# First-phase rebalancing: the split of the first full weight unit and the modulated-norm values move between GpSimd, ScalarE and VectorE

A Trainium2 kernel in raw Bass, reviewed for correctness before it was run.

## The reference

~~~python
import jax, jax.numpy as jnp
from jax import lax
import numpy as np
import math
D_MODEL = 1024
BATCH = 1
SEQ = 512
DEPTH = 1
CHUNK = 64
EPS = 1e-6
N_BRANCH = 2
CONV_DIM = D_MODEL
CONV_WIDTH = 3
SSM_EXPAND = 2
D_SSM = SSM_EXPAND * D_MODEL
SSM_HEAD_DIM = 64
SSM_HEADS = D_SSM // SSM_HEAD_DIM
SSM_GROUPS = 8
SSM_STATE = 128
SSM_CONV_WIDTH = 4
SSM_CONV_DIM = D_SSM + 2 * SSM_GROUPS * SSM_STATE
DT_MIN = 1e-3
DT_MAX = 1e-1
D_FF = 4 * D_MODEL
N_MOD = 6
def proj_sizes():
    return (N_BRANCH * D_MODEL,
            CONV_DIM, CONV_DIM, CONV_DIM,
            D_SSM,
            SSM_CONV_DIM,
            SSM_HEADS)
def rms_norm(x, w):
    xf = x.astype(jnp.float32)
    y = xf * lax.rsqrt(jnp.mean(xf * xf, axis=-1, keepdims=True) + EPS)
    return (y * w.astype(jnp.float32)).astype(x.dtype)
def causal_depthwise_conv(x, w):
    k = w.shape[0]
    return lax.conv_general_dilated(
        x, w[:, None, :].astype(x.dtype), window_strides=(1,), padding=((k - 1, 0),),
        dimension_numbers=('NWC', 'WIO', 'NWC'), feature_group_count=x.shape[-1])
def ssd_scan(x, a, b, c):
    bsz, seqlen, h, p = x.shape
    g, n = b.shape[-2:]
    r = h // g
    nc = seqlen // CHUNK
    def to_chunks(t):
        return jnp.moveaxis(t.reshape(bsz, nc, CHUNK, *t.shape[2:]), 1, 0)
    xs = (to_chunks(x.reshape(bsz, seqlen, g, r, p)),
          to_chunks(a.reshape(bsz, seqlen, g, r)),
          to_chunks(b), to_chunks(c))
    tril = jnp.tril(jnp.ones((CHUNK, CHUNK), dtype=bool))[None, :, :, None, None]
    def step(state, inp):
        xq, aq, bq, cq = inp
        a_cum = jnp.cumsum(aq, axis=1)
        seg = a_cum[:, :, None] - a_cum[:, None, :]
        decay = jnp.exp(jnp.where(tril, seg, -jnp.inf))
        scores = jnp.einsum('btgn,bsgn->btsg', cq, bq)
        y_diag = jnp.einsum('btsg,btsgr,bsgrp->btgrp', scores, decay, xq)
        y_off = jnp.einsum('btgn,bgrpn->btgrp', cq, state) * jnp.exp(a_cum)[..., None]
        to_end = jnp.exp(a_cum[:, -1:] - a_cum)
        new_state = (state * jnp.exp(a_cum[:, -1])[..., None, None]
                     + jnp.einsum('bsgn,bsgr,bsgrp->bgrpn', bq, to_end, xq))
        return new_state, y_diag + y_off
    state0 = jnp.zeros((bsz, g, r, p, n), jnp.float32)
    _, y = lax.scan(step, state0, xs)
    return jnp.moveaxis(y, 0, 1).reshape(bsz, seqlen, h, p)
def mixer_sublayer(u, w_in, conv_w, ssm_conv_w, ssm_conv_b, dt_bias, a_log, d_skip,
                   ssm_norm_w, w_conv_out, w_ssm_out, w_o):
    bsz, seqlen, _ = u.shape
    proj = u @ w_in
    split_at = [int(v) for v in np.cumsum(proj_sizes())[:-1]]
    gl, cb, cc, cx, z, xbc, dt = jnp.split(proj, split_at, axis=-1)
    y_conv = cb * causal_depthwise_conv(cc * cx, conv_w)
    p_conv = y_conv @ w_conv_out
    xbc = jax.nn.silu(causal_depthwise_conv(xbc, ssm_conv_w) + ssm_conv_b.astype(xbc.dtype))
    xbc = xbc.astype(jnp.float32)
    xs, bs, cs = jnp.split(xbc, [D_SSM, D_SSM + SSM_GROUPS * SSM_STATE], axis=-1)
    xs = xs.reshape(bsz, seqlen, SSM_HEADS, SSM_HEAD_DIM)
    bs = bs.reshape(bsz, seqlen, SSM_GROUPS, SSM_STATE)
    cs = cs.reshape(bsz, seqlen, SSM_GROUPS, SSM_STATE)
    dt = jax.nn.softplus(dt.astype(jnp.float32) + dt_bias.astype(jnp.float32))
    a = -jnp.exp(a_log.astype(jnp.float32))
    y = ssd_scan(xs * dt[..., None], dt * a, bs, cs)
    y = y + d_skip.astype(jnp.float32)[:, None] * xs
    y = y.reshape(bsz, seqlen, D_SSM) * jax.nn.silu(z.astype(jnp.float32))
    yg = y.reshape(bsz, seqlen, SSM_GROUPS, D_SSM // SSM_GROUPS)
    yg = yg * lax.rsqrt(jnp.mean(yg * yg, axis=-1, keepdims=True) + EPS)
    y = (yg.reshape(bsz, seqlen, D_SSM) * ssm_norm_w.astype(jnp.float32)).astype(u.dtype)
    p_ssm = y @ w_ssm_out
    g_conv, g_ssm = jnp.split(jax.nn.sigmoid(gl), 2, axis=-1)
    merged = g_conv * p_conv + g_ssm * p_ssm
    return merged @ w_o
def first_inputs(seed: int = 0) -> dict:
    key = jax.random.key(seed)
    ks = jax.random.split(key, 24)
    d_proj = sum(proj_sizes())
    f32 = jnp.float32
    def nrm(k, shape, scale):
        return jax.random.normal(k, shape, f32) * scale
    dt0 = jnp.exp(jax.random.uniform(ks[10], (DEPTH, SSM_HEADS), f32,
                                     np.log(DT_MIN), np.log(DT_MAX)))
    dt_bias = dt0 + jnp.log(-jnp.expm1(-dt0))
    return {
        "x": nrm(ks[0], (BATCH, SEQ, D_MODEL), 1.0),
        "c": nrm(ks[1], (BATCH, D_MODEL), 1.0),
        "w_ada": nrm(ks[2], (DEPTH, D_MODEL, N_MOD * D_MODEL), 0.5 * D_MODEL ** -0.5),
        "b_ada": nrm(ks[3], (DEPTH, N_MOD * D_MODEL), 0.02),
        "ln1": 1.0 + nrm(ks[4], (DEPTH, D_MODEL), 0.1),
        "ln2": 1.0 + nrm(ks[5], (DEPTH, D_MODEL), 0.1),
        "w_in": nrm(ks[6], (DEPTH, D_MODEL, d_proj), D_MODEL ** -0.5),
        "conv_w": nrm(ks[7], (DEPTH, CONV_WIDTH, CONV_DIM), CONV_WIDTH ** -0.5),
        "ssm_conv_w": nrm(ks[8], (DEPTH, SSM_CONV_WIDTH, SSM_CONV_DIM), SSM_CONV_WIDTH ** -0.5),
        "ssm_conv_b": nrm(ks[9], (DEPTH, SSM_CONV_DIM), 0.01),
        "dt_bias": dt_bias,
        "a_log": jnp.log(jax.random.uniform(ks[11], (DEPTH, SSM_HEADS), f32, 1.0, 16.0)),
        "d_skip": 1.0 + nrm(ks[12], (DEPTH, SSM_HEADS), 0.1),
        "ssm_norm_w": 1.0 + nrm(ks[13], (DEPTH, D_SSM), 0.1),
        "w_conv_out": nrm(ks[14], (DEPTH, CONV_DIM, D_MODEL), CONV_DIM ** -0.5),
        "w_ssm_out": nrm(ks[15], (DEPTH, D_SSM, D_MODEL), D_SSM ** -0.5),
        "w_o": nrm(ks[16], (DEPTH, D_MODEL, D_MODEL), D_MODEL ** -0.5),
        "w_up": nrm(ks[17], (DEPTH, D_MODEL, D_FF), D_MODEL ** -0.5),
        "w_down": nrm(ks[18], (DEPTH, D_FF, D_MODEL), D_FF ** -0.5),
        "final_norm": 1.0 + nrm(ks[19], (D_MODEL,), 0.1),
    }
def first_block(x, c, w_ada, b_ada, ln1, ln2, w_in, conv_w, ssm_conv_w, ssm_conv_b,
              dt_bias, a_log, d_skip, ssm_norm_w, w_conv_out, w_ssm_out, w_o,
              w_up, w_down, final_norm):
    bsz = x.shape[0]
    c_act = jax.nn.silu(c)
    for i in range(DEPTH):
        mod = (c_act @ w_ada[i] + b_ada[i]).reshape(bsz, N_MOD, D_MODEL)[:, :, None, :]
        shift1, scale1, gate1 = mod[:, 0], mod[:, 1], mod[:, 2]
        shift2, scale2, gate2 = mod[:, 3], mod[:, 4], mod[:, 5]
        u = rms_norm(x, ln1[i]) * (1.0 + scale1) + shift1
        mix = mixer_sublayer(u, w_in[i], conv_w[i], ssm_conv_w[i], ssm_conv_b[i], dt_bias[i],
                             a_log[i], d_skip[i], ssm_norm_w[i], w_conv_out[i],
                             w_ssm_out[i], w_o[i])
        x = x + gate1 * mix
        u2 = rms_norm(x, ln2[i]) * (1.0 + scale2) + shift2
        hid = jnp.square(jax.nn.relu(u2 @ w_up[i]))
        x = x + gate2 * (hid @ w_down[i])
    return rms_norm(x, final_norm)
N_HEADS_A = 8
HEAD_DIM_A = 64
N_IDX_HEADS = 16
IDX_DIM = 64
TOPK_MAX = 256
N_HEADS_B = 8
QK_NOPE_DIM = 64
QK_ROPE_DIM = 32
V_DIM_B = 64
Q_LORA = 384
KV_LORA = 256
D_MIX = N_HEADS_A * HEAD_DIM_A + N_HEADS_B * V_DIM_B
D_FF_2 = 2816
ROPE_THETA = 10000.0
Q_BLOCK = 128
PROJ_SIZES = (
    N_HEADS_A * HEAD_DIM_A,
    HEAD_DIM_A,
    HEAD_DIM_A,
    N_IDX_HEADS * IDX_DIM,
    IDX_DIM,
    N_IDX_HEADS,
    Q_LORA,
    KV_LORA,
    QK_ROPE_DIM,
)
D_PROJ = sum(PROJ_SIZES)
def rmsnorm(x, g):
    xf = x.astype(jnp.float32)
    y = xf * lax.rsqrt(jnp.mean(xf * xf, axis=-1, keepdims=True) + EPS)
    return (y * g.astype(jnp.float32)).astype(x.dtype)
def swiglu(x, w_gate, w_up, w_down):
    return (jax.nn.silu(x @ w_gate) * (x @ w_up)) @ w_down
def rope_tables(seq_len, dim):
    pos = jnp.arange(seq_len, dtype=jnp.float32)
    inv_freq = ROPE_THETA ** (-jnp.arange(0, dim, 2, dtype=jnp.float32) / dim)
    ang = pos[:, None] * inv_freq[None, :]
    return jnp.cos(ang), jnp.sin(ang)
def apply_rope(x, cos, sin):
    shape = (cos.shape[0],) + (1,) * (x.ndim - 3) + (cos.shape[1],)
    c = cos.reshape(shape)
    s = sin.reshape(shape)
    xf = x.astype(jnp.float32)
    x1, x2 = jnp.split(xf, 2, axis=-1)
    return jnp.concatenate([x1 * c - x2 * s, x1 * s + x2 * c], axis=-1).astype(x.dtype)
def block_slice(a, start):
    return lax.dynamic_slice_in_dim(a, start, Q_BLOCK, axis=1)
def dsa_sparse_attention(q, k, v, q_idx, k_idx, w_idx):
    B, T = q.shape[0], q.shape[1]
    top_k = min(TOPK_MAX, T // 4)
    n_blocks = T // Q_BLOCK
    key_pos = jnp.arange(T)
    scale = HEAD_DIM_A ** -0.5
    idx_scale = (N_IDX_HEADS * IDX_DIM) ** -0.5
    def one_block(i):
        s0 = i * Q_BLOCK
        qb = block_slice(q, s0)
        qib = block_slice(q_idx, s0)
        wb = block_slice(w_idx, s0).astype(jnp.float32) * idx_scale
        qpos = s0 + jnp.arange(Q_BLOCK)
        causal = key_pos[None, :] <= qpos[:, None]
        idx_logits = jnp.einsum('bqhd,bsd->bqhs', qib, k_idx).astype(jnp.float32)
        score = jnp.einsum('bqh,bqhs->bqs', wb, jax.nn.relu(idx_logits))
        score = jnp.where(causal[None], score, -jnp.inf)
        _, sel = lax.top_k(score, top_k)
        valid = sel <= qpos[None, :, None]
        kg = jax.vmap(lambda kb, ib: kb[ib])(k, sel)
        vg = jax.vmap(lambda vb, ib: vb[ib])(v, sel)
        att = jnp.einsum('bqhd,bqkd->bqhk', qb, kg).astype(jnp.float32) * scale
        att = jnp.where(valid[:, :, None, :], att, -jnp.inf)
        p = jax.nn.softmax(att, axis=-1)
        return jnp.einsum('bqhk,bqkd->bqhd', p.astype(vg.dtype), vg)
    out = lax.map(one_block, jnp.arange(n_blocks))
    return jnp.moveaxis(out, 0, 1).reshape(B, T, N_HEADS_A * HEAD_DIM_A)
def mla_attention(c_q, c_kv, k_rope, g_q_lat, g_kv_lat, w_uq, w_ukv, cos_b, sin_b):
    B, T = c_q.shape[0], c_q.shape[1]
    n_blocks = T // Q_BLOCK
    key_pos = jnp.arange(T)
    scale = (QK_NOPE_DIM + QK_ROPE_DIM) ** -0.5
    q = (rmsnorm(c_q, g_q_lat) @ w_uq).reshape(B, T, N_HEADS_B, QK_NOPE_DIM + QK_ROPE_DIM)
    q_nope, q_pe = q[..., :QK_NOPE_DIM], q[..., QK_NOPE_DIM:]
    q_pe = apply_rope(q_pe, cos_b, sin_b)
    kv = (rmsnorm(c_kv, g_kv_lat) @ w_ukv).reshape(B, T, N_HEADS_B, QK_NOPE_DIM + V_DIM_B)
    k_nope, v = kv[..., :QK_NOPE_DIM], kv[..., QK_NOPE_DIM:]
    k_pe = apply_rope(k_rope, cos_b, sin_b)
    def one_block(i):
        s0 = i * Q_BLOCK
        qn = block_slice(q_nope, s0)
        qp = block_slice(q_pe, s0)
        qpos = s0 + jnp.arange(Q_BLOCK)
        causal = key_pos[None, :] <= qpos[:, None]
        s = (jnp.einsum('bqhd,bshd->bhqs', qn, k_nope)
             + jnp.einsum('bqhr,bsr->bhqs', qp, k_pe)).astype(jnp.float32) * scale
        s = jnp.where(causal[None, None], s, -jnp.inf)
        p = jax.nn.softmax(s, axis=-1)
        return jnp.einsum('bhqs,bshd->bqhd', p.astype(v.dtype), v)
    out = lax.map(one_block, jnp.arange(n_blocks))
    return jnp.moveaxis(out, 0, 1).reshape(B, T, N_HEADS_B * V_DIM_B)
def second_inputs(seed: int = 0) -> dict:
    key = jax.random.key(seed)
    ks = jax.random.split(key, 20)
    def w(k, shape, fan_in):
        return jax.random.normal(k, shape, jnp.float32) * (fan_in ** -0.5)
    def gain(k, shape):
        return 1.0 + 0.1 * jax.random.normal(k, shape, jnp.float32)
    L = DEPTH
    return {
        "x": jax.random.normal(ks[0], (BATCH, SEQ, D_MODEL), jnp.float32),
        "g_ffn1": gain(ks[1], (L, D_MODEL)),
        "w1_gate": w(ks[2], (L, D_MODEL, D_FF_2), D_MODEL),
        "w1_up": w(ks[3], (L, D_MODEL, D_FF_2), D_MODEL),
        "w1_down": w(ks[4], (L, D_FF_2, D_MODEL), D_FF_2),
        "g_mix": gain(ks[5], (L, D_MODEL)),
        "w_in": w(ks[6], (L, D_MODEL, D_PROJ), D_MODEL),
        "g_q_lat": gain(ks[7], (L, Q_LORA)),
        "g_kv_lat": gain(ks[8], (L, KV_LORA)),
        "w_uq": w(ks[9], (L, Q_LORA, N_HEADS_B * (QK_NOPE_DIM + QK_ROPE_DIM)), Q_LORA),
        "w_ukv": w(ks[10], (L, KV_LORA, N_HEADS_B * (QK_NOPE_DIM + V_DIM_B)), KV_LORA),
        "w_out": w(ks[11], (L, D_MIX, D_MODEL), D_MIX),
        "g_ffn2": gain(ks[12], (L, D_MODEL)),
        "w2_gate": w(ks[13], (L, D_MODEL, D_FF_2), D_MODEL),
        "w2_up": w(ks[14], (L, D_MODEL, D_FF_2), D_MODEL),
        "w2_down": w(ks[15], (L, D_FF_2, D_MODEL), D_FF_2),
        "g_final": gain(ks[16], (D_MODEL,)),
    }
def second_block(x, g_ffn1, w1_gate, w1_up, w1_down, g_mix, w_in, g_q_lat, g_kv_lat,
              w_uq, w_ukv, w_out, g_ffn2, w2_gate, w2_up, w2_down, g_final):
    B, T, _ = x.shape
    cos_a, sin_a = rope_tables(T, HEAD_DIM_A)
    cos_i, sin_i = rope_tables(T, IDX_DIM)
    cos_b, sin_b = rope_tables(T, QK_ROPE_DIM)
    split_points = [int(v) for v in np.cumsum(PROJ_SIZES)[:-1]]
    for l in range(DEPTH):
        x = x + 0.5 * swiglu(rmsnorm(x, g_ffn1[l]), w1_gate[l], w1_up[l], w1_down[l])
        h = rmsnorm(x, g_mix[l])
        p = h @ w_in[l]
        qa, ka, va, qi, ki, wi, cq, ckv, kr = jnp.split(p, split_points, axis=-1)
        qa = apply_rope(qa.reshape(B, T, N_HEADS_A, HEAD_DIM_A), cos_a, sin_a)
        ka = apply_rope(ka, cos_a, sin_a)
        qi = apply_rope(qi.reshape(B, T, N_IDX_HEADS, IDX_DIM), cos_i, sin_i)
        ki = apply_rope(ki, cos_i, sin_i)
        out_a = dsa_sparse_attention(qa, ka, va, qi, ki, wi)
        out_b = mla_attention(cq, ckv, kr, g_q_lat[l], g_kv_lat[l], w_uq[l], w_ukv[l], cos_b, sin_b)
        x = x + jnp.concatenate([out_a, out_b], axis=-1) @ w_out[l]
        x = x + 0.5 * swiglu(rmsnorm(x, g_ffn2[l]), w2_gate[l], w2_up[l], w2_down[l])
    return rmsnorm(x, g_final)
def setup_inputs(seed=0):
    out = dict(first_inputs(seed))
    for name, value in second_inputs(seed + 1).items():
        if name != "x":
            out[name + "_2"] = value
    return out
def reference(
    x, c, w_ada, b_ada, ln1, ln2, w_in, conv_w, ssm_conv_w, ssm_conv_b, dt_bias, a_log, d_skip,
    ssm_norm_w, w_conv_out, w_ssm_out, w_o, w_up, w_down, final_norm, g_ffn1_2, w1_gate_2,
    w1_up_2, w1_down_2, g_mix_2, w_in_2, g_q_lat_2, g_kv_lat_2, w_uq_2, w_ukv_2, w_out_2,
    g_ffn2_2, w2_gate_2, w2_up_2, w2_down_2, g_final_2,
):
    x = first_block(
        x, c, w_ada, b_ada, ln1, ln2, w_in, conv_w, ssm_conv_w, ssm_conv_b, dt_bias, a_log,
        d_skip, ssm_norm_w, w_conv_out, w_ssm_out, w_o, w_up, w_down, final_norm,
    )
    return second_block(
        x, g_ffn1_2, w1_gate_2, w1_up_2, w1_down_2, g_mix_2, w_in_2, g_q_lat_2, g_kv_lat_2,
        w_uq_2, w_ukv_2, w_out_2, g_ffn2_2, w2_gate_2, w2_up_2, w2_down_2, g_final_2,
    )
_drawn_inputs = setup_inputs
def setup_inputs(seed=0):
    import zlib
    import numpy as np
    out = dict(_drawn_inputs(seed))
    spreads = {}
    factors = {'ssm_conv_b': 8.0,
     'd_skip': 4.972,
     'g_q_lat_2': 5.78,
     'g_kv_lat_2': 3.131,
     'g_ffn2_2': 3.033}
    for name, (base, spread) in spreads.items():
        noise = np.random.default_rng([zlib.crc32(name.encode()), seed]).standard_normal(out[name].shape)
        drawn = base * np.exp(spread * noise) if base else spread * noise
        out[name] = __import__('jax').numpy.asarray(drawn.astype(out[name].dtype))
    for name, factor in factors.items():
        out[name] = (out[name] * factor).astype(out[name].dtype)
    return out
~~~

## The kernel before

This version passed the check below.

Parts that the change does not touch are left out, as marked.

~~~python
from contextlib import ExitStack, contextmanager
import numpy as np
import concourse.bass as bass
from concourse import mybir
F32 = mybir.dt.float32
F32R = mybir.dt.float32r
ALU = mybir.AluOpType
ACT = mybir.ActivationFunctionType
AX_X = mybir.AxisListType.X
P = 128
T = 512
TB = T // P
D = 1024
KB = D // P
UC = 256
UNIT = KB * UC
EPS = 1e-6
NEG = -1e30
TAKEN = -3e38
HEADS, HEAD_DIM = 32, 64
D_SSM = HEADS * HEAD_DIM
GROUPS, STATE = 8, 128
RH = HEADS // GROUPS
GW = RH * HEAD_DIM
CONV_BLOCKS = (D_SSM + 2 * GROUPS * STATE) // P
XB = D_SSM // P
C_GL, C_CB, C_CC, C_CX, C_Z = 0, 2 * D, 3 * D, 4 * D, 5 * D
C_X = C_Z + D_SSM
C_B = C_X + D_SSM
C_C = C_B + GROUPS * STATE
C_DT = C_C + GROUPS * STATE
D_FF = 4 * D
D_FF_2 = 2816
NH, HD = 8, 64
IDX_HEADS = 16
TOPK = 128
ROPE = 32
QH = HD + ROPE
LATB = 5
C_KA, C_QI, C_KI, C_LAT, C_KR = 512, 640, 1664, 1744, 2384
M_VA, M_KI, M_WI, M_KR, M_W = 64, 128, 192, 208, 240
TILES_START = KB
TILES_SCAN = TILES_START + 1 + GROUPS * (6 + 8) + 8
TILES_BEFORE_UP = TILES_SCAN + 8 + 16 + 16 + 8
TILES_BEFORE_MIX2 = TILES_SCAN + 8 + 16 + 16 + 8 + 64 + 68
VECS, VROWS = 24, 77
PAD = 12
HALVES = (slice(0, T // 2), slice(T // 2, T))
OPS_BEFORE_OUT = KB + 2 * GROUPS + 2 * KB
XREADY_END = 8 + 8 + 32 + 8 + 24 + 8 + 24 + 8
NLAT, NALL = 32, 64
STEPS = NALL + 6
B_TURN, B_FIRST, B_EVERY = {32: 4, 33: 5, 34: 6, 37: 7}, 39, 3
SPLIT_B, SPLIT_A_HIGH, SPLIT_A_LOW = 35, 50, 52
A_TURN = {46: 0, 54: 1, 62: 2}
POOL_OF_FOUR = LATB + 2 + 4 * (2 + 12) + 3 * 4
SOFF = {1: 0, 2: 256, 3: 640}
def pool_bank(n):
    return n % 4 if n < POOL_OF_FOUR else n % 2
def score_part(n):
    return n // 6, n % 2, n % 3 + 1
def item(i):
    if i < NLAT:
        h, q = divmod(i, TB)
    else:
        q, h = divmod(i - NLAT, NH)
    return h, q, (q + 1) * P
class Tally:
    def __init__(self, name):
        self.name, self.base, self.per, self.i, self.local = name, 0, 0, None, 0
    def add(self, n=1):
        self.local += n
    def now(self, more=0):
        v = self.base + self.local + more
        return v + self.per * self.i if self.i is not None and self.per else v
class Tallies:
    def __init__(self):
        self.all = {}
    def __getitem__(self, name):
        if name not in self.all:
            self.all[name] = Tally(name)
        return self.all[name]
@contextmanager
def turns(eng, n, tallies, per):
# ... lines 85 to 92 left out
    for t in tallies.all.values():
        t.base, t.local, t.i, t.per = t.base + t.per * n, 0, None, 0
def r32(ap):
    return ap.bitcast(F32)
def build(nc, a, out):
    ctx = ExitStack()
    with ctx:
        def sem(name):
            return ctx.enter_context(nc.semaphore(name))
        def fixed(name, shape, dt=F32):
            return ctx.enter_context(nc.sbuf_tensor(name, shape, dt))
# ... lines 104 to 132 left out
        G = [ctx.enter_context(nc.psum_tensor(f"G{b}", [P, T], F32)) for b in range(4)]
        X = [ctx.enter_context(nc.psum_tensor(f"X{b}", [P, T], F32)) for b in range(4)]
        def phase(*specs):
            with ExitStack() as st:
                return [st.enter_context(nc.sbuf_tensor(s[0], s[1], s[2] if len(s) > 2 else F32)) for s in specs]
# ... lines 138 to 142 left out
        adacc = araw.pop()
        xn = [araw[k // 4][:, k % 4 * T:(k % 4 + 1) * T] for k in range(KB)]
        _, xs = phase(("ahi_n", [P, KB, T], F32R), ("xs", [P, TB, D]))
        (pacc, pre, cv, xf, zs, xdt, xw, btok, sm, seg, bc, states, yf, yhi, ylo, dts, dtw) = after_a(
# ... lines 147 to 153 left out
        DT, AC, EAC, TOEND, EEND, TMP = range(6)
        (_, bhi, blo, braw0, braw1, _, qc, ccs, pb, badacc) = after_a(
            "_c", ("pacc_c", [P, KB, T]), ("bhi", [P, KB, T], F32R), ("blo", [P, KB, T], F32R), ("braw0", [P, UNIT]),
            ("braw1", [P, UNIT]), ("pad_c", [P, PAD]), ("qc", [P, KB, T]), ("ccs", [P, 2, T]), ("pb", [P, 2, 2 + T]),
            ("badacc", [P, 2, UC]))
        braw = [braw0, braw1]
        (_, _, _, clo, _, chi, xwhi, xwlo) = after_a(
            "_m", ("pacc_m", [P, KB, T]), ("bhi_m", [P, KB, T], F32R), ("blo_m", [P, KB, T], F32R),
            ("clo", [P, KB, T], F32R), ("pad_m", [P, PAD]), ("chi", [P, KB, T], F32R),
            ("xwhi", [P, UNIT], F32R), ("xwlo", [P, UNIT], F32R))
        (hhi, hlo, gs, rr, gf, fraw0, fraw1, facc) = after_a(
            "_f", ("hhi", [P, KB, T], F32R), ("hlo", [P, KB, T], F32R), ("gs", [P, 2, T]), ("rr", [P, T]),
            ("gf", [P, KB]), ("fraw0", [P, UNIT]), ("fraw1", [P, UNIT]), ("facc", [P, 2, UC]))
        fraw = [fraw0, fraw1]
        (kF, otok, pT, qF, qaF, kaF, kiF, va, wix, score, tab64, tab32, qtok, rtmp, vt, rl, biasM, rtok, sm1, nmx,
         sums, rec, m8) = after_a(
            "_t", ("kF", [QH, NH, T]), ("otok", [P, TB, D]), ("pT", [P, 2, T]), ("qF", [QH, NH, T]),
            ("qaF", [P, 4, T]), ("kaF", [P, T]), ("kiF", [P, T]), ("va", [P, TB, HD]), ("wix", [P, TB, IDX_HEADS]),
            ("score", [P, 1152]), ("tab64", [P, 2, TB, HD]), ("tab32", [P, 2, TB, ROPE]), ("qtok", [P, TB, 4 * QH]),
            ("rtmp", [P, T]), ("vt", [P, TB, D // 2]), ("rl", [P, 2, T]), ("biasM", [P, T]),
            ("rtok", [P, 2, TB]), ("sm1", [P, 8]), ("nmx", [P, 16]), ("sums", [P, 16]), ("rec", [P, 16]),
            ("m8", [P, 8]))
        (lat, _, lhi, llo) = after_a("_l", ("lat", [P, TB, LATB * P]), ("lat_pad", [P, 4 * P * NH - TB * LATB * P]),
                                     ("lhi", [P, LATB, T], F32R), ("llo", [P, LATB, T], F32R))
        kk = rl[:, 0, :].rearrange("p (b n) -> p b n", b=TB)
        krt = triu[:].rearrange("p (b n) -> p b n", b=TB)
        nmask = v1
        (_, _, _, _, _, xg, r4, xout) = after_a(
            "_x", ("hhi_x", [P, KB, T], F32R), ("hlo_x", [P, KB, T], F32R), ("gs_x", [P, 2, T]), ("rr_x", [P, T]),
            ("gf_x", [P, KB]), ("xg", [P, KB, T]), ("r4", [P, TB]), ("xout", [P, TB, D]))
        pw = [sq[:, 0, :], sq[:, 1, :], ss[:], rinv[:]]
        vec_landed, x_landed, c_landed = sem("vec_landed"), sem("x_landed"), sem("c_landed")
        factor_ready, coef_ready, first_low = sem("factor_ready"), sem("coef_ready"), sem("first_low")
        scaled, xn_free, xn_done, dt_ready = sem("scaled"), sem("xn_free"), sem("xn_done"), sem("dt_ready")
        landed = [sem(f"landed{s}") for s in range(2)]
        ada_landed = [sem(f"ada_landed{s}") for s in range(2)]
        first_landed = [sem(f"first_landed{u}") for u in range(8)]
        tab_landed = sem("tab_landed")
        hi_split, lo_split = sem("hi_split"), sem("lo_split")
        tile_done = sem("tile_done")
        g_free = [sem(f"g_free{b}") for b in range(4)]
        aux_done = sem("aux_done")
        x_free = [sem(f"x_free{b}") for b in range(4)]
        gone = sem("gone")
        dve_step, act_step = sem("dve_step"), sem("act_step")
        vec_ready = sem("vec_ready")
        x_ready = sem("x_ready")
        sq_ready, ss_added, rt_ready = sem("sq_ready"), sem("ss_added"), sem("rt_ready")
        val_ready, val_hi = sem("val_ready"), sem("val_hi")
        act_ready = sem("act_ready")
        ada_acc, ada_used = sem("ada_acc"), sem("ada_used")
        dskip_ready = sem("dskip_ready")
        sg_ready, sg_used = sem("sg_ready"), sem("sg_used")
        c_ready = sem("c_ready")
        gf_ready, fx_ready = sem("gf_ready"), sem("fx_ready")
        gr_ready = sem("gr_ready")
        prep_a, prep_v = sem("prep_a"), sem("prep_v")
        acT_ready = sem("acT_ready")
        pre_ready, cv_ready, xf_ready = sem("pre_ready"), sem("cv_ready"), sem("xf_ready")
        xw_ready = sem("xw_ready")
# ... lines 214 to 226 left out
        acum_dram = nc.dram_tensor("acum_dram", [HEADS, T], F32, kind="Internal").ap()
# ... lines 228 to 239 left out
        def _(sp):
# ... lines 241 to 243 left out
            def load(*pieces, k=KB, n=UC):
                s = slot[0]
                slot[0] ^= 1
                if started[0] >= 2:
                    sp.wait_ge(lo_split, t["n"].now(-1))
                started[0] += 1
                at = 0
                for src in pieces:
                    w = src.shape[-1]
                    dst = unit(raw[s], k, n)[:, :, at:at + w]
                    sp.dma_start(dst, src).then_inc(landed[s], 16)
                    at += w
                t["n"].add()
# ... lines 257 to 291 left out
            def scan_turn(g, gemm, ssd, outp):
# ... lines 293 to 305 left out
                if outp:
                    sl = slot[0]
                    slot[0] ^= 1
                    sp.wait_ge(lo_split, t["n"].now(-1))
                    sp.dma_start(raw[sl][:, :].rearrange("p (o b n) -> p o b n", o=1, b=2),
                                 w_ssm[:, bass.ds(g - 2, 1), :, :]).then_inc(landed[sl], 16)
                    t["n"].add()
                if gemm:
# ... lines 314 to 322 left out
            def out_load(g):
                sl = slot[0]
                slot[0] ^= 1
                sp.wait_ge(lo_split, t["n"].now(-1))
                sp.dma_start(raw[sl][:, :].rearrange("p (o b n) -> p o b n", o=1, b=2), w_ssm[:, g:g + 1, :, :])\
                    .then_inc(landed[sl], 16)
                t["n"].add()
            conv_load(C_CC, 0)
# ... lines 331 to 416 left out
        def _(pe):
            t = Tallies()
            slot = [0]
            def next_unit():
                s = slot[0]
                slot[0] ^= 1
                t["n"].add()
                pe.wait_ge(lo_split, t["n"].now())
                return s
            def take_g(b):
# ... lines 427 to 678 left out
            for u in range(2):
                pair.append(next_unit())
                for m in range(2):
                    half_tile(pair[u], m, 0, unit(whi[pair[u]]), unit(wlo[pair[u]]), chi, clo).then_inc(half_done, 1)
            for u in range(2):
                for m in range(2):
                    pe.wait_ge(xa_ready, 2 * u + m + 1)
                    half_tile(pair[u], m, 1, unit(whi[pair[u]]), unit(wlo[pair[u]]), chi, clo).then_inc(tile_done, 1)
                    if u == 0 and m == 0:
                        half_sum(1, 0)
            def slab(ups, k, last=False, src=(ahi, alo), hid=(hhi, hlo)):
                for j in range(ups):
                    fm_unit(*src)
# ... lines 692 to 950 left out
        def _(act):
            t = Tallies()
            slot = [0]
            def split_next(loads=1, aside=None):
                s = slot[0]
                slot[0] ^= 1
                t[f"land{s}"].add(16 * loads)
                act.wait_ge(landed[s], t[f"land{s}"].now())
                if aside is not None:
                    act.activation(aside[:], raw[s][:], ACT.Copy).then_inc(hi_split, 1)
                    return
                if s or t["tile"].i is not None or t["tile"].now():
                    act.wait_ge(tile_done, t["tile"].now())
                act.activation(whi[s][:], raw[s][:], ACT.Copy).then_inc(hi_split, 1)
            def tile():
                t["tile"].add()
# ... lines 967 to 982 left out
            def root(bank, b, width):
                act.activation(warm[:], epsT[:], ACT.Sqrt)
                aux()
                act.activation(rinv[:], bank[:], ACT.Sqrt, bias=epsT[:], scale=1.0 / width).then_inc(rt_ready, 1)
            def high(dst, src, bias=None):
                t["val"].add()
                act.wait_ge(val_ready, t["val"].now())
                if bias is None:
                    act.activation(dst, src, ACT.Copy).then_inc(val_hi, 1)
                else:
                    act.activation(dst, src, ACT.Identity, bias=bias).then_inc(val_hi, 1)
            def norm(hi=None, lo_bias=None):
                squares()
                root(X[1], 1, D)
                if hi is not None:
                    for k in range(KB):
                        high(hi[:, k, :], sq[:, k % 2, :], None if lo_bias is None else lo_bias[:, k:k + 1])
            act.dma_start(xin[:], a["x"][0].rearrange("(b p) n -> p b n", p=P)).then_inc(x_landed, 16)
            for u in range(8):
                act.dma_start(araw[u][:], a["w_ada"][0][u * P:(u + 1) * P, 0:UNIT]).then_inc(first_landed[u], 16)
            aux()
            act.activation(cact[:], X[0][:, 0:KB], ACT.Silu).then_inc(c_ready, 1)
            act.wait_ge(c_ready, 1)
            act.sem_inc(x_free[0], 1)
            act.wait_ge(gone, 2)
            act.wait_ge(x_landed, 16)
            for b in range(TB):
                link(act.activation(sq[:].rearrange("p m n -> p (m n)"), xin[:, b, :], ACT.Square, accum_out=s4[:, b:b + 1]))
            act.activation(s4[:], s4[:], ACT.Sqrt, bias=epsT[:], scale=1.0 / D).then_inc(rt_ready, 1)
            def copy_x(k):
                tile()
                t["x"].add()
                act.activation(xT[:, k, :], G[k % 4][:], ACT.Copy).then_inc(x_ready, 1)
                act.wait_ge(x_ready, t["x"].now())
                act.sem_inc(g_free[k % 4], 1)
            for k in range(4):
                copy_x(k)
            act.wait_ge(factor_ready, 1)
            for b in range(2):
                act.activation(xs[:, b, :], xin[:, b, :], ACT.Identity, scale=s4[:, b:b + 1]).then_inc(scaled, 1)
            for k in range(4, KB):
                copy_x(k)
            act.wait_ge(xn_free, 1)
            for k in range(KB):
                act.wait_ge(xn_done, k + 1)
                act.activation(xn[k], G[k % 4][:], ACT.Copy).then_inc(g_free[k % 4], 1)
            t["aux"].add(2)
            t["land0"].add(16)
            act.wait_ge(landed[0], 16)
            slot[0] = 1
            act.activation(whi[0][:, 0:KB * HEADS], raw[0][:, 0:KB * HEADS], ACT.Copy).then_inc(hi_split, 1)
            split_next()
            act.wait_ge(coef_ready, 1)
            for k in range(KB):
                act.activation(ahi[:, k, :], xn[k], ACT.Identity, scale=coef[:, k:k + 1], bias=modT[:, 0, k:k + 1])\
                    .then_inc(val_hi, 1)
            t["val"].add(KB)
            tile()
            act.activation(ss[0:HEADS, :], G[0][0:HEADS, :], ACT.Copy).then_inc(dt_ready, 1)
            act.wait_ge(dt_ready, 1)
            act.sem_inc(g_free[0], 1)
            def unit(loads=1):
                s = slot[0] ^ 1
                split_next(loads)
                return s
            first = unit(2)
            act.wait_ge(prep_v, 1)
            z, e, w = dts[:, TMP], dts[:, DT], dts[:, AC]
            link(act.activation(e, z, ACT.Abs))
            link(act.activation(e, e, ACT.Exp, scale=-1.0))
            act.activation(dtw[:, 1, :], dtw[:, 1, :], ACT.Exp).then_inc(prep_a, 1)
            act.wait_ge(prep_v, 2)
            act.activation(dts[:, EAC], w, ACT.Ln).then_inc(prep_a, 1)
            def conv_in(b, m, blk):
                tile()
                act.activation(cv[:, m, :], G[b][:], ACT.Identity, scale=v1T[:, 3, bass.ds(blk, 1)],
                               bias=v2T[:, bass.ds(convb0 + blk, 1)])
                t["pre"].add()
                act.activation(pre[:, m, 3:3 + T], G[b][:], ACT.Copy).then_inc(pre_ready, 1)
                act.wait_ge(pre_ready, t["pre"].now())
                act.sem_inc(g_free[b], 1)
            def scan_parts(g, conv=None):
                t["aux"].add(2)
                aux()
                act.activation(btok[:], X[2][:].rearrange("p (c n) -> p c n", c=TB), ACT.Copy)\
                    .then_inc(x_free[2], 1)
                t["aux"].add(1)
                t["bc"].add(16)
                act.wait_ge(bc_landed, t["bc"].now())
                for r in range(RH):
                    for c in range(TB):
                        last = act.activation(seg[:, r, c * P:(c + 1) * P], bc[:, r, c * P:(c + 1) * P], ACT.Relu,
                                              bias=dts[:, AC, c, bass.ds((g - 1) * RH + r, 1)], scale=-1.0)
                    last.then_inc(seg_ready, 1)
                for r in range(RH):
# ... lines 1078 to 1080 left out
                    act.wait_ge(seg_ready, t["seg"].now())
                    act.activation(seg[:, r, :], seg[:, r, :], ACT.Exp, scale=-1.0).then_inc(exp_ready, 1)
            def y_squares():
                for b in range(2):
# ... lines 1085 to 1128 left out
            aux()
            act.activation(acT[0:HEADS, :], X[2][0:HEADS, :], ACT.Copy).then_inc(acT_ready, 1)
            act.wait_ge(prep_v, 4)
            act.activation(dts[:, EAC], X[0][:, 0:P].rearrange("p (c h) -> p c h", c=TB), ACT.Exp)
# ... lines 1133 to 1208 left out
            def half_root(bank, half):
                h = HALVES[half]
                aux()
                act.activation(rinv[:, h], bank[:, h], ACT.Sqrt, bias=epsT[:], scale=1.0 / D).then_inc(rt_ready, 1)
            def half_highs(half, first, n):
                for k in range(first, first + n):
# ... lines 1215 to 1242 left out
            early = [second, unit()]
            def stream(hi, gain, k, twice=False):
                t["x"].add()
                act.wait_ge(x_ready, t["x"].now())
                act.activation(hi[:, k, :], xT[:, k, :], ACT.Identity, scale=gain[:, k:k + 1]).then_inc(val_hi, 1)
                if k >= 2:
                    act.wait_ge(ss_added, t["ss"].now(max(1, k - 2)))
# ... lines 1250 to 1272 left out
            def second_out(first):
                for b in range(first, first + 2):
                    act.activation(xout[:, b, T:D], X[b][:], ACT.Identity, scale=r4[:, b:b + 1]).then_inc(second_scaled, 1)
            def swiglu(hid, loads_after=1, last=False, twice=False):
                unit()
                root(X[1], 1, D)
                if twice:
                    t["aux"].add()
                    t["x"].add(KB)
                    act.wait_ge(fx_ready, 1)
                    act.activation(rr[:], rr[:], ACT.Sqrt, bias=epsT[:]).then_inc(rt_ready, 1)
                t["tile"].add(2)
                unit()
# ... lines 1286 to 1332 left out
                def weigh(k, h):
                    act.activation(sq[:, k % 2, h], xT[:, k, h], ACT.Square).then_inc(sq_ready, 1)
                    act.activation(xg[:, k, h], xT[:, k, h], ACT.Identity, scale=gfinT[:, k:k + 1]).then_inc(xg_ready, 1)
                def final(k):
                    t["x"].add()
# ... lines 1338 to 1341 left out
                def half_out(first):
                    for b in range(first, first + 2):
                        act.activation(xout[:, b, 0:T], X[b][:], ACT.Copy).then_inc(x_free[b], 1)
                slab(4, first=True)
                slab(4)
# ... lines 1347 to 1349 left out
            def fm(dst, w=P):
                b = pooled()
                t["fm"].add()
                act.activation(dst, X[b][0:w, :], ACT.Copy).then_inc(fm_ready, 1)
                act.wait_ge(fm_ready, t["fm"].now())
                act.sem_inc(x_free[b], 1)
# ... lines 1356 to 1370 left out
            def attend(i):
# ... lines 1372 to 1376 left out
                if 2 <= i < NALL + 2:
                    w = item(i - 2)[2]
                    b = pooled()
                    if i >= 4:
                        act.wait_ge(pv_done, i - 3)
                    act.activation(pT[:, i % 2, 0:w], X[b][:, 0:w], ACT.Copy).then_inc(pT_ready, 1)
                    act.wait_ge(pT_ready, i - 1)
                    act.sem_inc(x_free[b], 1)
            def latent_highs(first, n):
                for j in range(first, first + n):
                    b = pooled()
                    act.activation(lhi[:, j, :], X[b][:], ACT.Identity, scale=v3T[:, latg0 + j:latg0 + j + 1])\
                        .then_inc(val_hi, 1)
            unit()
            for u in range(3):
# ... lines 1392 to 1394 left out
                if u == 1:
                    act.activation(warm[:], epsT[:], ACT.Sqrt)
                    aux()
                    act.activation(rtok[:, 0, :], X[2][:, 0:TB], ACT.Sqrt, bias=epsT[:], scale=1.0 / D).then_inc(rt_ready, 1)
                for half in range(2):
                    tile()
# ... lines 1401 to 1410 left out
            link(act.activation(sm1[:, 0:4], sm1[:, 0:4], ACT.Sqrt, bias=epsT[:], scale=1.0 / 384))
            act.activation(sm1[:, 4:8], sm1[:, 4:8], ACT.Sqrt, bias=epsT[:], scale=1.0 / 256).then_inc(lat_ready, 1)
            t["tile"].add(2)
            unit()
# ... lines 1415 to 1440 left out
            def block_highs(q):
                b = pooled()
                act.activation(ahi[:, 0:4, q * P:(q + 1) * P], X[b][:].rearrange("p (k n) -> p k n", k=4), ACT.Copy)\
                    .then_inc(val_hi, 1)
            for i in range(2 * 16, STEPS):
                attend(i)
                if i in B_TURN:
                    if i == NLAT:
                        act.wait_ge(tile_done, t["tile"].now())
                    b = pooled()
                    act.activation(ahi[:, B_TURN[i], :], X[b][:], ACT.Copy).then_inc(val_hi, 1)
                if i == SPLIT_B:
                    unit()
                if i == SPLIT_A_HIGH:
                    t["tile"].add(4)
                    unit()
                    t["tile"].add(4)
                if i in A_TURN:
                    block_highs(A_TURN[i])
            block_highs(3)
            for u in range(2):
                unit()
                t["tile"].add(4)
                for k in range(4 * u, 4 * u + 4):
                    stream(hhi, gf2T, k)
            swiglu(ahi, last=True)
            aux()
            act.activation(r4[:, 2:TB], G[2 * slot[0]][:, 2:TB], ACT.Sqrt, bias=epsT[:], scale=1.0 / D).then_inc(rt_ready, 1)
            aux()
            act.wait_ge(r4_ready, 2)
            second_out(2)
        @block.gpsimd
        def _(pool):
            pool.memset(ones[:], 1.0).then_inc(gone, 1)
            pool.memset(epsT[:], EPS).then_inc(gone, 1)
            pool.wait_ge(vec_landed, 16 * VECS)
            pool.tensor_copy(v3[0:XB, :].rearrange("b (r d) -> b r d", r=2),
                             dskip[:].unsqueeze(2).broadcast_to([XB, 2, HEAD_DIM])).then_inc(dskip_ready, 1)
            pool.wait_ge(x_ready, KB)
            pool.wait_ge(scaled, TB)
            pool.memset(pacc[:], 0.0).then_inc(gone, 1)
            pool.wait_ge(hi_split, 2)
            pool.tensor_tensor(wlo[1][:], raw[1][:], r32(whi[1][:]), ALU.subtract).then_inc(first_low, 1)
        @block.vector
        def _(dve):
            t = Tallies()
            slot = [0]
            tt, ts, stt = dve.tensor_tensor, dve.tensor_scalar, dve.scalar_tensor_tensor
            def unit(last=False, aside=None):
                s = slot[0]
                if aside is not None:
                    slot[0] ^= 1
                    t["hi"].add()
                    dve.wait_ge(hi_split, t["hi"].now())
                    tt(aside[1][:], raw[s][:], r32(aside[0][:]), ALU.subtract).then_inc(lo_split, 1)
                elif not last:
                    slot[0] ^= 1
                    t["hi"].add()
                    dve.wait_ge(hi_split, t["hi"].now())
                    tt(wlo[s][:], raw[s][:], r32(whi[s][:]), ALU.subtract).then_inc(lo_split, 1)
                return s ^ 1
            def tile():
                t["tile"].add()
                dve.wait_ge(tile_done, t["tile"].now())
            def aux():
                t["aux"].add()
                dve.wait_ge(aux_done, t["aux"].now())
            def link(ins):
                t["step"].add()
                ins.then_inc(dve_step, 1)
                dve.wait_ge(dve_step, t["step"].now())
            def signal(ins, s, name, free=None):
                t[name].add()
                ins.then_inc(s, 1)
                if free is not None:
                    dve.wait_ge(s, t[name].now())
                    dve.sem_inc(free, 1)
            def low(dst, hi, src, bias=None):
                t["vhi"].add()
                t["op"].add()
                dve.wait_ge(val_hi, t["vhi"].now())
                if bias is None:
                    tt(dst, src, r32(hi), ALU.subtract).then_inc(act_ready, 1)
                else:
                    stt(dst, src, bias, r32(hi), ALU.add, ALU.subtract).then_inc(act_ready, 1)
            def add_squares():
                for k in range(1, KB):
# ... lines 1528 to 1535 left out
            def invert(b):
# ... lines 1537 to 1540 left out
                t["aux"].add()
            def norm_split(hi, lo, gain, bias=None):
                add_squares()
                invert(1)
# ... lines 1545 to 1556 left out
            def token_factors():
                t["rt"].add()
                dve.wait_ge(rt_ready, t["rt"].now())
                dve.reciprocal(s4[:], s4[:]).then_inc(factor_ready, 1)
                dve.wait_ge(factor_ready, 1)
                for b in range(2, TB):
                    ts(xs[:, b, :], xin[:, b, :], s4[:, b:b + 1], None, ALU.mult).then_inc(scaled, 1)
# ... lines 1564 to 1577 left out
            dve.wait_ge(c_ready, 1)
            for k in range(KB):
                dve.wait_ge(first_landed[k], 16)
                if k == 0:
                    link(ts(adacc[:], araw[k][:], cact[:, k:k + 1], None, ALU.mult))
                elif k < KB - 1:
                    link(stt(adacc[:], araw[k][:], cact[:, k:k + 1], adacc[:], ALU.mult, ALU.add))
                else:
                    for h in (slice(D, 2 * D), slice(0, D)):
                        stt(adacc[:, h], araw[k][:, h], cact[:, k:k + 1], adacc[:, h], ALU.mult, ALU.add).then_inc(ada_acc, 1)
                if k == 1:
                    dve.sem_inc(xn_free, 1)
                    token_factors()
            t["ada"].add(8)
            t["hi"].add()
            dve.wait_ge(hi_split, t["hi"].now())
            n0 = KB * HEADS
            tt(wlo[0][:, 0:n0], raw[0][:, 0:n0], r32(whi[0][:, 0:n0]), ALU.subtract).then_inc(lo_split, 1)
            slot[0] = 1
            t["aux"].add()
            aux()
            dve.tensor_copy(v2T[:], X[1][:, P:2 * P])
            dve.tensor_copy(v1T[:], X[1][:, 0:P].rearrange("p (j b) -> p j b", j=4))
            link(dve.tensor_copy(v3T[:, 0:VROWS], X[1][:, 2 * P:2 * P + VROWS]))
            dve.sem_inc(x_free[1], 1)
            slot[0] = 0
            t["hi"].add()
            dve.wait_ge(ada_used, 8)
            link(tt(modT[:, 0:2, :], X[3][:, 0:2 * KB].rearrange("p (j k) -> p j k", j=2),
                    badaT[:, 0:2 * KB].rearrange("p (j k) -> p j k", j=2), ALU.add))
            dve.sem_inc(x_free[3], 1)
            stt(coef[:], modT[:, 1, :], 1.0, ln1T, ALU.add, ALU.mult).then_inc(coef_ready, 1)
            dve.wait_ge(coef_ready, 1)
            dve.wait_ge(xn_done, KB)
            def value(k):
                if k >= 2:
                    dve.wait_ge(act_ready, t["op"].now())
                signal(ts(sq[:, k % 2, :], xn[k], coef[:, k:k + 1], modT[:, 0, k:k + 1], ALU.mult, ALU.add),
                       val_ready, "val")
            value(0)
            for k in range(KB):
                if k + 1 < KB:
                    value(k + 1)
                dve.wait_ge(val_ready, k + 1)
                low(alo[:, k, :], ahi[:, k, :], sq[:, k % 2, :])
            dve.wait_ge(first_low, 1)
            dve.sem_inc(lo_split, 1)
            dve.wait_ge(gone, 3)
            link(dve.memset(pre[:, :, 0:3], 0.0))
            t["tile"].add()
            first = unit()
            dve.wait_ge(vec_landed, 16 * VECS)
            aux()
            heads = lambda kind: dts[:, kind]
            over = lambda j: dtw[:, j, :].unsqueeze(1).broadcast_to([P, TB, HEADS])
            tt(heads(TMP), X[0][:, 0:P].rearrange("p (c h) -> p c h", c=TB), over(0), ALU.add).then_inc(prep_v, 1)
            dve.wait_ge(prep_v, 1)
            dve.sem_inc(x_free[0], 1)
            dve.wait_ge(prep_a, 1)
            ts(heads(AC), heads(DT), 1.0, None, ALU.add).then_inc(prep_v, 1)
            dve.wait_ge(prep_v, 2)
            link(ts(heads(TOEND), heads(AC), -1.0, None, ALU.add))
            link(ts(heads(EEND), heads(TOEND), 0.0, None, ALU.is_equal))
            link(tt(heads(TOEND), heads(TOEND), heads(EEND), ALU.add))
            link(dve.reciprocal(heads(TOEND), heads(TOEND)))
            link(tt(heads(TOEND), heads(TOEND), heads(DT), ALU.mult))
            dve.wait_ge(prep_a, 2)
            link(tt(heads(TOEND), heads(TOEND), heads(EAC), ALU.mult))
            link(tt(heads(EEND), heads(EEND), heads(DT), ALU.mult))
            link(tt(heads(TOEND), heads(TOEND), heads(EEND), ALU.add))
            link(stt(heads(DT), heads(TMP), 0.0, heads(TOEND), ALU.max, ALU.add))
            stt(heads(TMP), heads(DT), -1.0, over(1), ALU.mult, ALU.mult).then_inc(prep_v, 1)
            def convs(first, blks):
                steps = []
# ... lines 1652 to 1914 left out
            def first_half(k):
                h, s, m = HALVES[0], pair[k // 2 - 2], k % 2
                dve.wait_ge(half_done, k - 3)
                stt(xT[:, k, h], G[2 * s + m][:, h], modT[:, 2, k:k + 1], xT[:, k, h], ALU.mult, ALU.add).then_inc(xa_ready, 1)
            def second_half(k):
                h, s, m = HALVES[1], pair[k // 2 - 2], k % 2
# ... lines 1921 to 1980 left out
            early = [second, unit()]
            def stream(hi, lo, gain, k, twice=False):
                t["vhi"].add()
                t["op"].add()
                dve.wait_ge(val_hi, t["vhi"].now())
                stt(lo[:, k, :], xT[:, k, :], gain[:, k:k + 1], r32(hi[:, k, :]), ALU.mult, ALU.subtract)\
                    .then_inc(act_ready, 1)
# ... lines 1988 to 2024 left out
            def swiglu(hid, last=False, twice=False):
# ... lines 2026 to 2041 left out
                def slab(pairs, last=False, first=False):
                    for u in range(pairs):
# ... lines 2044 to 2049 left out
                        for m in range(2):
# ... lines 2051 to 2054 left out
                            dve.sem_inc(g_free[2 * s + m], 1)
                            tt(sq[:, m, :], sq[:, m, :], norms[:], ALU.mult).then_inc(val_ready, 1)
                            t["val"].add()
                            if twice and u == 0 and first and m == 1:
# ... lines 2059 to 2132 left out
            def rope(dst, src, tmp, tab, half, w):
                heads = src.shape[2]
                h = w // 2
                def row(j, lo, hi):
                    return tab[:, j, 2 * half:2 * half + 2, lo:hi].unsqueeze(2).broadcast_to([P, 2, heads, hi - lo])
                tt(dst, src, row(0, 0, w), ALU.mult)
# ... lines 2139 to 2156 left out
            def latent_lows(first, n):
                for j in range(first, first + n):
                    b = pool_bank(t["pool"].local)
                    t["pool"].add()
                    t["vhi"].add()
                    dve.wait_ge(val_hi, t["vhi"].now())
                    signal(stt(llo[:, j, :], X[b][:], v3T[:, latg0 + j:latg0 + j + 1], r32(lhi[:, j, :]), ALU.mult,
                               ALU.subtract), act_ready, "op", x_free[b])
# ... lines 2165 to 2215 left out
            def rope96(dst, src, b):
                h = ROPE // 2
                tmp = rtmp[:, 0:4 * ROPE].rearrange("p (h d) -> p h d", h=4)
                def row(j, lo, hi):
                    return tab32[:, j, b, lo:hi].unsqueeze(1).broadcast_to([P, 4, hi - lo])
                tt(dst, src, row(0, 0, ROPE), ALU.mult)
# ... lines 2222 to 2320 left out
            def block_low(q):
                b = pool_bank(t["pool"].local)
                t["pool"].add()
                t["vhi"].add()
                dve.wait_ge(val_hi, t["vhi"].now())
                cut = slice(q * P, (q + 1) * P)
                signal(tt(alo[:, 0:4, cut], X[b][:].rearrange("p (k n) -> p k n", k=4), r32(ahi[:, 0:4, cut]),
# ... lines 2328 to 2336 left out
            for i in range(2 * 16, STEPS):
# ... lines 2338 to 2345 left out
                if i in B_TURN:
# ... lines 2347 to 2349 left out
                    t["vhi"].add()
                    dve.wait_ge(val_hi, t["vhi"].now())
                    signal(tt(alo[:, k, :], X[b][:], r32(ahi[:, k, :]), ALU.subtract), act_ready, "op", x_free[b])
                if i in (SPLIT_B, SPLIT_A_LOW):
# ... lines 2354 to 2363 left out
INPUTS = ("x", "c", "w_ada", "b_ada", "ln1", "ln2", "w_in", "conv_w", "ssm_conv_w", "ssm_conv_b", "dt_bias",
# ... lines 2365 to 2383 left out
def kernel(**inputs):
# ... lines 2385 to 2389 left out
    for name, value in {**given, **constants()}.items():
        value = np.ascontiguousarray(value)
        arrays[f"in_{name}"] = value
        aps[name] = nc.dram_tensor(f"in_{name}", value.shape, mybir.dt.from_np(value.dtype), kind="ExternalInput").ap()
    out = nc.dram_tensor("out_x", (1, T, D), F32, kind="ExternalOutput").ap()
# ... lines 2395 to 2398 left out
~~~

## The change

The change shortens the start of the kernel by taking GpSimd out of the first weight split and spreading the first norm's work. ScalarE rounds unit 1 in two halves, signalling `first_hi` and `hi_split`, so VectorE can form the low part of the first half while the second is still being rounded. VectorE now computes only the first `OWN` = 5 full-precision values of the modulated norm. ScalarE computes the other three in place in `xn[k]` and announces them on `own_value`, and VectorE subtracts `ahi` from them directly.

~~~diff
--- before.py
+++ after.py
@@ -50,8 +50,9 @@
 XREADY_END = 8 + 8 + 32 + 8 + 24 + 8 + 24 + 8
 NLAT, NALL = 32, 64
 STEPS = NALL + 6
 B_TURN, B_FIRST, B_EVERY = {32: 4, 33: 5, 34: 6, 37: 7}, 39, 3
+OWN = 5
 SPLIT_B, SPLIT_A_HIGH, SPLIT_A_LOW = 35, 50, 52
 A_TURN = {46: 0, 54: 1, 62: 2}
 POOL_OF_FOUR = LATB + 2 + 4 * (2 + 12) + 3 * 4
 SOFF = {1: 0, 2: 256, 3: 640}
@@ -182,9 +183,9 @@
             "_x", ("hhi_x", [P, KB, T], F32R), ("hlo_x", [P, KB, T], F32R), ("gs_x", [P, 2, T]), ("rr_x", [P, T]),
             ("gf_x", [P, KB]), ("xg", [P, KB, T]), ("r4", [P, TB]), ("xout", [P, TB, D]))
         pw = [sq[:, 0, :], sq[:, 1, :], ss[:], rinv[:]]
         vec_landed, x_landed, c_landed = sem("vec_landed"), sem("x_landed"), sem("c_landed")
-        factor_ready, coef_ready, first_low = sem("factor_ready"), sem("coef_ready"), sem("first_low")
+        factor_ready, coef_ready, first_hi, own_value = sem("factor_ready"), sem("coef_ready"), sem("first_hi"), sem("own_value")
         scaled, xn_free, xn_done, dt_ready = sem("scaled"), sem("xn_free"), sem("xn_done"), sem("dt_ready")
         landed = [sem(f"landed{s}") for s in range(2)]
         ada_landed = [sem(f"ada_landed{s}") for s in range(2)]
         first_landed = [sem(f"first_landed{u}") for u in range(8)]
@@ -1030,14 +1031,22 @@
             t["land0"].add(16)
             act.wait_ge(landed[0], 16)
             slot[0] = 1
             act.activation(whi[0][:, 0:KB * HEADS], raw[0][:, 0:KB * HEADS], ACT.Copy).then_inc(hi_split, 1)
-            split_next()
+            slot[0] = 0
+            t["land1"].add(16)
+            act.wait_ge(landed[1], 16)
+            act.activation(whi[1][:, 0:UNIT // 2], raw[1][:, 0:UNIT // 2], ACT.Copy).then_inc(first_hi, 1)
+            act.activation(whi[1][:, UNIT // 2:UNIT], raw[1][:, UNIT // 2:UNIT], ACT.Copy).then_inc(hi_split, 1)
             act.wait_ge(coef_ready, 1)
             for k in range(KB):
                 act.activation(ahi[:, k, :], xn[k], ACT.Identity, scale=coef[:, k:k + 1], bias=modT[:, 0, k:k + 1])\
                     .then_inc(val_hi, 1)
             t["val"].add(KB)
+            act.wait_ge(val_hi, KB)
+            for k in range(OWN, KB):
+                act.activation(xn[k], xn[k], ACT.Identity, scale=coef[:, k:k + 1], bias=modT[:, 0, k:k + 1])\
+                    .then_inc(own_value, 1)
             tile()
             act.activation(ss[0:HEADS, :], G[0][0:HEADS, :], ACT.Copy).then_inc(dt_ready, 1)
             act.wait_ge(dt_ready, 1)
             act.sem_inc(g_free[0], 1)
@@ -1478,10 +1487,8 @@
                              dskip[:].unsqueeze(2).broadcast_to([XB, 2, HEAD_DIM])).then_inc(dskip_ready, 1)
             pool.wait_ge(x_ready, KB)
             pool.wait_ge(scaled, TB)
             pool.memset(pacc[:], 0.0).then_inc(gone, 1)
-            pool.wait_ge(hi_split, 2)
-            pool.tensor_tensor(wlo[1][:], raw[1][:], r32(whi[1][:]), ALU.subtract).then_inc(first_low, 1)
         @block.vector
         def _(dve):
             t = Tallies()
             slot = [0]
@@ -1601,8 +1608,13 @@
             link(dve.tensor_copy(v3T[:, 0:VROWS], X[1][:, 2 * P:2 * P + VROWS]))
             dve.sem_inc(x_free[1], 1)
             slot[0] = 0
             t["hi"].add()
+            half = UNIT // 2
+            dve.wait_ge(first_hi, 1)
+            tt(wlo[1][:, 0:half], raw[1][:, 0:half], r32(whi[1][:, 0:half]), ALU.subtract)
+            dve.wait_ge(hi_split, t["hi"].now())
+            tt(wlo[1][:, half:UNIT], raw[1][:, half:UNIT], r32(whi[1][:, half:UNIT]), ALU.subtract).then_inc(lo_split, 1)
             dve.wait_ge(ada_used, 8)
             link(tt(modT[:, 0:2, :], X[3][:, 0:2 * KB].rearrange("p (j k) -> p j k", j=2),
                     badaT[:, 0:2 * KB].rearrange("p (j k) -> p j k", j=2), ALU.add))
             dve.sem_inc(x_free[3], 1)
@@ -1615,14 +1627,15 @@
                 signal(ts(sq[:, k % 2, :], xn[k], coef[:, k:k + 1], modT[:, 0, k:k + 1], ALU.mult, ALU.add),
                        val_ready, "val")
             value(0)
             for k in range(KB):
-                if k + 1 < KB:
+                if k + 1 < OWN:
                     value(k + 1)
-                dve.wait_ge(val_ready, k + 1)
-                low(alo[:, k, :], ahi[:, k, :], sq[:, k % 2, :])
-            dve.wait_ge(first_low, 1)
-            dve.sem_inc(lo_split, 1)
+                if k < OWN:
+                    dve.wait_ge(val_ready, k + 1)
+                else:
+                    dve.wait_ge(own_value, k + 1 - OWN)
+                low(alo[:, k, :], ahi[:, k, :], sq[:, k % 2, :] if k < OWN else xn[k])
             dve.wait_ge(gone, 3)
             link(dve.memset(pre[:, :, 0:3], 0.0))
             t["tile"].add()
             first = unit()
~~~

## The check

The check is the build for the chip, then a run in the instruction-level simulator with its race detector on. The run must end, and the outputs must be finite and agree with the reference within bounds. The ways it can end:

A. it passes
B. a data race: two accesses to the same memory (SBUF, PSUM or DRAM) that nothing orders, a PSUM bank conflict among them
C. a semaphore race: a wait that different increments can meet, or an increment or clear that is not ordered with a wait and can change what the wait sees
D. deadlock or hang: instructions wait on each other for ever, whether the build finds the cycle, the simulator stops, or the run times out
E. NaN or inf turns up in an output or on the way
F. wrong values: finite, but they differ from the reference by more than the check allows
G. a read of memory that was never written or still holds another tile's data, or an access out of bounds
H. the build refuses the kernel: no space, an operand or instruction that the hardware rules do not allow, or a check of the builder such as low-precision accumulation
I. the chip stops the program with an error

## The review, before the run

**Unit 1 split.** ScalarE writes `whi[1]` in halves of 1024, and VectorE waits `first_hi` ≥ 1 and then `hi_split` ≥ 2. `hi_split` still gets one increment per unit. `lo_split` reaches 2 from the second subtract. The first subtract carries no increment, but it precedes on the same in-order engine, as with the `v2T`/`v1T`/`v3T` copies closed by one `link`. SP may then refill `raw[1]`, since both readers are done. Safe.

**The dropped wait in `split_next`.** The old call waited `tile_done` ≥ 8. ScalarE has already passed that count in the eight `copy_x` calls. `slot[0]` ends at 0 and `land1` at 16, as before. Safe.

**`lo_split` reaching 2 earlier.** Previously it came after the eight `low` calls were issued. PE uses `alo` first in the dt product, whose unit was already released by `lo_split` 1. The order for `alo` must therefore come from `act_ready`, which still gets eight increments. Probably safe; PE's side is not shown.

**`xn[5..7]` in place.** `act.wait_ge(val_hi, KB)` closes ScalarE's own reads for `ahi` before the overwrite. VectorE no longer reads these slices in `value`. It waits `own_value` ≥ 1, 2, 3 for k = 5, 6, 7. Later buffers over the same bytes are written by ScalarE after a `tile_done` that should follow `act_ready` ≥ 8. The nearby memset of `pre[:, :, 0:3]` lies over `xn[0]` to `xn[3]`, not over these slices, and VectorE has waited for its own reads of those in `value` (`val_ready`) and for ScalarE's (`val_hi`). Small risk.

**New cycles at the start.** VectorE now waits for `hi_split` 2 before making `coef`. ScalarE produces it before its `coef_ready` wait, and the load is one of SP's first two, which need no `lo_split`. The own values come before ScalarE's `tile()` for dt, so PE can get all of `alo`. No cycle here.

**Numerics.** The low part is value minus its rounded high, with the affine computed by the same ScalarE form as `ahi`. Fine.

**`val_ready`: the least trusted place.** Its producer in this block is `value`, through `signal(..., val_ready, "val")`.
- Before: `value(0)` plus seven calls in the loop gave 8 increments. ScalarE matched this with `t["val"].add(KB)`.
- After: `value(0)` plus `if k + 1 < OWN` gives calls for 0 to 4, so 5 increments. The other three values signal `own_value` instead.
- ScalarE's `t["val"].add(KB)` is unchanged, so its tally still says 8.

VectorE's waits inside the block stop at 5 (`dve.wait_ge(val_ready, k + 1)` under `k < OWN`), so the block itself completes. The damage comes later. `high` does `t["val"].add()` and then `act.wait_ge(val_ready, t["val"].now())`. Its first call after this block waits for 9, while the matching VectorE signal raises the semaphore only to 6.

The `sq` pair lets VectorE run about two values ahead, to 7. Then its `low` waits for a `val_hi` that only this `high` can give. ScalarE waits for VectorE and VectorE for ScalarE.

A producer that ran further ahead would not help. The deficit of three is never repaid, so the final `high` would still wait for three increments that never come. No changed line adds three to `val_ready` or changes ScalarE's `add(KB)` to `add(OWN)`. The waits are too high rather than too low, so nothing is read early and no wrong values or race appear first.

Chances: A 4%, B 3%, C 2%, D 87%, E 0.5%, F 1.5%, G 1%, H 1%, I 0%.

Forecast: D

## The result

The version deadlocked.

~~~text
DeadlockException: Deadlock detected!
simulate(): machine quiescent with 7 timeline(s) still parked — deadlock:
  core 0 I-10211: parked on SemWait { wait: SyncWait { sync_type: semaphore, id: 144, ant_name: Some("val_ready"), wait_mode: sem_ge_reg, wait_value: None, wait_reg: Some("Activation_tmp_10208") }, receive_overhead_ns: 8 }
  core 0 I-10213: parked on DeviceAcquire { device: Engine { engine: Activation, component: WAIT_STAGE }, role: OTHER, parts: DeviceParts { mask: 65535, mode: 0 } }
  core 0 I-12867: parked on SemWait { wait: SyncWait { sync_type: semaphore, id: 145, ant_name: Some("val_hi"), wait_mode: sem_ge_reg, wait_value: None, wait_reg: Some("DVE_tmp_12864") }, receive_overhead_ns: 7 }
  core 0 I-12869: parked on DeviceAcquire { device: Engine { engine: DVE, component: WAIT_STAGE }, role: OTHER, parts: DeviceParts { mask: 65535, mode: 0 } }
  core 0 I-16583: parked on SemWait { wait: SyncWait { sync_type: semaphore, id: 96, ant_name: Some("barrier_Pool_Activation_PE_DVE_SP_gather"), wait_mode: sem_ge_imm, wait_value: Some(4), wait_reg: None }, receive_overhead_ns: 8 }
  core 0 I-16586: parked on SemWait { wait: SyncWait { sync_type: semaphore, id: 125, ant_name: Some("lo_split"), wait_mode: sem_ge_reg, wait_value: None, wait_reg: Some("SP_tmp_104") }, receive_overhead_ns: 0 }
  core 0 I-16638: parked on SemWait { wait: SyncWait { sync_type: semaphore, id: 125, ant_name: Some("lo_split"), wait_mode: sem_ge_reg, wait_value: None, wait_reg: Some("PE_tmp_1421") }, receive_overhead_ns: 12 }
  Core 0: DVE waits for ACT, ACT waits for DVE.
  The program has branches, so an instruction said to be still to come may never run.
  Core 0: DVE is stuck at I-12867 (TensorTensor, kernel.py:1530): val_hi (Sem145) is 8 and must be >= 9. ACT I-10211 (Activation, kernel.py:992) would add 1, but ACT is stuck at it; 132 more instructions would add to it.
  Core 0: ACT is stuck at I-10211 (Activation, kernel.py:992): val_ready (Sem144) is 7 and must be >= 9. DVE I-12820 (TensorScalarPtr, kernel.py:1755) adds 1 on each pass of its loop, and DVE is stuck in that loop at I-12867; 99 more instructions would add to it.
  Core 0: PL is stuck at I-16583 (EventSemaphore, just after kernel.py:1490): barrier_Pool_Activation_PE_DVE_SP_gather (Sem96) is 0 and must be >= 4. SP I-16580 (Drain, just after kernel.py:415) would add 1, but comes 250 instructions after I-16586, where SP is stuck; 3 more instructions would add to it.
[cut]
~~~

## The repair

A later version passed the same check. Against the failing version:

~~~diff
--- before.py
+++ after.py
@@ -1035,19 +1035,19 @@
             slot[0] = 0
             t["land1"].add(16)
             act.wait_ge(landed[1], 16)
             act.activation(whi[1][:, 0:UNIT // 2], raw[1][:, 0:UNIT // 2], ACT.Copy).then_inc(first_hi, 1)
             act.activation(whi[1][:, UNIT // 2:UNIT], raw[1][:, UNIT // 2:UNIT], ACT.Copy).then_inc(hi_split, 1)
             act.wait_ge(coef_ready, 1)
             for k in range(KB):
                 act.activation(ahi[:, k, :], xn[k], ACT.Identity, scale=coef[:, k:k + 1], bias=modT[:, 0, k:k + 1])\
                     .then_inc(val_hi, 1)
-            t["val"].add(KB)
+            t["val"].add(OWN)
             act.wait_ge(val_hi, KB)
             for k in range(OWN, KB):
                 act.activation(xn[k], xn[k], ACT.Identity, scale=coef[:, k:k + 1], bias=modT[:, 0, k:k + 1])\
                     .then_inc(own_value, 1)
             tile()
             act.activation(ss[0:HEADS, :], G[0][0:HEADS, :], ACT.Copy).then_inc(dt_ready, 1)
             act.wait_ge(dt_ready, 1)
             act.sem_inc(g_free[0], 1)
             def unit(loads=1):
~~~

## Why

**The fault.** Two lines about `val_ready` stopped agreeing. On VectorE the change narrowed the producer: `value(0)` plus `if k + 1 < OWN:` now runs `value` for k = 0 to 4. That is five `signal(..., val_ready, "val")` increments where there had been eight. The last three values moved to ScalarE and signal `own_value` instead. On ScalarE the line that books those increments stayed as it was: `t["val"].add(KB)`. ScalarE's tally then says 8 while the semaphore stands at 5.

The first block does not notice. VectorE's waits there stop at 5 under `if k < OWN:`, and the other three trips wait on `own_value`. ScalarE does not wait on `val_ready` there at all.

**How the message comes about.** The next user on ScalarE is `high`. It does `t["val"].add()` and then `act.wait_ge(val_ready, t["val"].now())`, so it waits for 8 + 1 = 9. The tool shows ScalarE stuck at kernel.py:992 with "val_ready (Sem144) is 7 and must be >= 9". Seven is the five from the first block plus two later ones; the tool names I-12820, in the loop where VectorE is stuck, as an instruction that adds to it.

In code order on VectorE:
- The signals that took `val_ready` from 5 to 7 come first.
- The `low` at kernel.py:1530 comes next. It waits for `val_hi` ≥ 9, and `val_hi` is 8 from ScalarE's eight `ahi` instructions.
- Any further `val_ready` signal comes after that `low`; the tool says that I-12820 adds one on each pass of the loop.

In code order on ScalarE, the wait for `val_ready` ≥ 9 gates I-10211, and I-10211 is the instruction that would raise `val_hi` to 9. So ScalarE waits for VectorE's later signals, and VectorE waits for ScalarE's I-10211. The tool says the same: "DVE waits for ACT, ACT waits for DVE."

SP and PE are parked on `lo_split`, which at that stage only VectorE raises. GpSimd is parked at the closing barrier. All three follow from the first two.

With the old count the same place held: eight plus the same two gives 10, which is at least 9.

**The repair.** It is one line, `t["val"].add(OWN)`. ScalarE's tally becomes 5, its first `high` waits for 6, and VectorE reaches 7 before it needs `val_hi` 9. This is a cure. The tally again equals the increments really issued, so each `high` waits for its own value. A booking smaller than five would have let the first `high` pass its wait before its value was signalled.

Nothing else differs between the failing and the passing version. The split of unit 1 in halves with `first_hi`, the in-place `xn[k]` with `own_value`, the earlier second `lo_split` increment and the removal of the GpSimd subtract therefore did not have to change to end the hang. They stand unchanged in the version that passed.

**Not settled.** The code around kernel.py:1755 is left out, so why VectorE runs exactly two signals ahead is inferred. The pass on which it stopped is not shown. That a producer running further ahead would still fall three short at the last `high` follows from the totals, as far as the code is shown; not run.

## On a chip

Yes, the same counts would hang a chip: each engine waits for an increment that the other is blocked from giving, and the execute would time out. This rests on the code's counts and on the Trainium skill's page "Debugging Trainium Hangs", which lists an unsatisfiable set of semaphore waits among the causes of a hang. No chip run is shown.

## The review in hindsight

The review was right, in letter and in cause. The deciding step was counting `val_ready` on both sides of the change, "After: `value(0)` plus `if k + 1 < OWN` gives calls for 0 to 4, so 5 increments", and setting that against the unchanged `t["val"].add(KB)`. It then followed the wrong tally past the block that looked complete, to the next `high`, and predicted a wait for 9 with the semaphore at 7 and VectorE held in `low` on `val_hi`. The tool reports those numbers.

One support was weaker than it was written. "The `sq` pair lets VectorE run about two values ahead" was stated about a loop whose code is left out. The figure of two came true, but that the `sq` pair is the reason is not shown. The review guarded against this by arguing from the total deficit of three as well.

The doubts it left open about `alo` and about the in-place `xn` slices are answered, as far as one simulated run with the race detector goes, by the repaired version, which passed with those lines unchanged.

## What to carry to other kernels

When part of a loop's work moves to another engine or another semaphore, recount the old semaphore on every engine that keeps a running total of it, including lines that book many increments at once, such as `add(KB)`. The block that was edited can finish cleanly while the stale total first bites at the next wait built from it. Compare producer increments with each consumer's tally at the end of the block, not only with the waits inside it.
